# A change to a kernel

A Trainium2 kernel in raw Bass. Each change is traced through the code before it is run; then its result is given, and at the end why.

## The inputs

From the reference program:

~~~python
D_MODEL = 2048
BATCH = 1
SEQ = 256
DEPTH = 1
CHUNK = 64
D_CONV = 1024
CONV_WIDTH = 31
N_HEADS = 16
HEAD_DIM = 64
D_ATTN = N_HEADS * HEAD_DIM
IDX_HEADS = 16
IDX_DIM = 64
TOPK_MAX = 256
Q_BLOCK = 128
N_BRANCH = 2
D_FF = -(-8 * D_MODEL // (3 * 256)) * 256
EPS = 1e-6
SZ_GLU = 2 * D_CONV
SZ_IQ = IDX_HEADS * IDX_DIM
SZ_GATE = N_BRANCH * D_MODEL
OFF_1 = SZ_GLU
OFF_2 = OFF_1 + D_ATTN
OFF_3 = OFF_2 + D_ATTN
OFF_4 = OFF_3 + D_ATTN
OFF_5 = OFF_4 + SZ_IQ
OFF_6 = OFF_5 + IDX_DIM
OFF_7 = OFF_6 + IDX_HEADS
D_IN = OFF_7 + SZ_GATE
MIX_WIDTH = D_MODEL
ATTN_WIDTH = MIX_WIDTH // 2
CONV_WIDTH_2 = MIX_WIDTH - ATTN_WIDTH
N_HEADS_2 = 8
HEAD_DIM_2 = ATTN_WIDTH // N_HEADS_2
QK_DIM = HEAD_DIM_2 // 2
CONV_K = 3
D_FF_2 = ((8 * D_MODEL + 3 * 256 - 1) // (3 * 256)) * 256
N_BUCKETS = 32
MAX_DISTANCE = 128
NORM_EPS = 1e-6
SUBLN_EPS = 1e-5
IN_COLS = 3 * ATTN_WIDTH + 3 * CONV_WIDTH_2
_drawn_inputs = setup_inputs
def setup_inputs(seed=0):
    out = dict(first_inputs(seed))
    for name, value in second_inputs(seed + 1).items():
        if name != "x":
            out[name + "_2"] = value
    return out
def setup_inputs(seed=0):
    import zlib
    import numpy as np
    out = dict(_drawn_inputs(seed))
    spreads = {}
    factors = {'b_conv_ln': 5.285,
     'g_post_ffn': 2.715,
     'lambda_q2_2': 8.0,
     'lambda_k2_2': 8.0,
     'lambda_q1_2': 8.0,
     'lambda_k1_2': 8.0,
     'subln_gain_2': 2.93}
    for name, (base, spread) in spreads.items():
        noise = np.random.default_rng([zlib.crc32(name.encode()), seed]).standard_normal(out[name].shape)
        drawn = base * np.exp(spread * noise) if base else spread * noise
        out[name] = __import__('jax').numpy.asarray(drawn.astype(out[name].dtype))
    for name, factor in factors.items():
        out[name] = (out[name] * factor).astype(out[name].dtype)
    return out
~~~

## The kernel

This version passes the check below. Parts that the changes do not touch are left out, as marked.

~~~python
from collections import namedtuple
import numpy as np
import concourse.bass as bass
from concourse import mybir
T = 256
D = 2048
KW = 31
FCUT = [(0, 24), (24, 20)]
NRAW = 4
NSPL = 3
AHEAD = 2
ACTK = 24
FIRST = [10, 11, 0, 2, 1, 3, 8, 4, 5, 6]
Unit = namedtuple("Unit", "kind src off kt n tag value")
Piece = namedtuple("Piece", "unit half kt n chunk ks")
# ... lines 16 to 37 left out
        self.before = None
class Plan:
    def __init__(self):
        self.units, self.pieces, self.chunks = [], [], []
        self.ada_at, self.mark = {}, {}
        self.later, self.owed, self.turn = [], 0.0, 0
        self.ada_no = {}
        self.count = {"ACT": 0, "DVE": 0}
        self.last_of = {}
    def ada(self, queue, n):
        for tag in [queue.pop(0) for _ in range(min(n, len(queue)))]:
            self.ada_no[tag] = len(self.ada_no) + 1
            self.ada_at.setdefault(len(self.pieces), []).append(len(self.units))
            self.units.append(Unit("ada", "w_ada", (tag[0] * 16 + tag[1]) * 128 * 2048, 4, 512, tag, self.ada_no[tag]))
    def chunk(self, kind, j, x, by, st=None, first=True, last=True, apart=False, evictions=2):
        if st is None:
            st = self.turn
            self.turn ^= 1
        ch = Chunk(kind, j, x, st, first, last, apart, by)
        ch.before = self.last_of.get(st) if first else None
        self.chunks.append(ch)
        if last:
            for _ in range(evictions):
                self.count[by] += 1
                ch.emptied.append(self.count[by])
            self.last_of[st] = ch
        return ch
    def mm(self, ch, src, off, kt, n, k0, share=0.0):
        for half in range(2):
            h = kt // 2
            ch.p1 = len(self.pieces)
            ch.p0 = ch.p1 if ch.p0 is None else ch.p0
            self.pieces.append(Piece(len(self.units), half, h, n, ch, range(k0 + half * h, k0 + half * h + h)))
        self.units.append(Unit("mm", src, off, kt, n, None, None))
        self.owed += share
        if self.owed >= 1:
            self.owed -= 1
            self.ada(self.later, 1)
    def three(self, chs, src, blocks):
        order = [(ch, half) for half in range(2) for ch in chs]
        for i, c in enumerate(blocks):
            for half in range(2):
                ch, h = order[2 * i + half]
                ch.p1 = len(self.pieces)
                ch.p0 = ch.p1 if ch.p0 is None else ch.p0
                self.pieces.append(Piece(len(self.units), half, 2, 512, ch, range(2 * h, 2 * h + 2)))
            self.units.append(Unit("mm", src, c * 4 * 128 * 2048, 4, 512, None, None))
            yield i
# ... lines 86 to 91 stand in the diff
    p = Plan()
    early = [(w, c) for c in range(16) for w in (1, 0)]
    p.later += [(2, c) for c in range(16)]
    p.later += [(w, c) for w in (4, 3) for c in range(16)]
    p.ada(early, 4)
    three = [p.chunk("first0", 0, "h", "ACT", st=0, first=True, last=False)]
    three += [p.chunk("part", (0, n), "h", "ACT", st=3 if n % 2 else 1) for n in (1, 2)]
    for i in p.three(three, "w_in", FIRST[:3]):
        p.ada(early, 2)
    for j in range(4):
        for n, c in enumerate(FIRST):
            if (j, n) in [(0, 0), (0, 1), (0, 2)]:
                continue
            if n == 0:
                ch = p.chunk("first0", j, "h", "ACT", st=0, first=j == 0, last=j == 3)
            else:
                ch = p.chunk("part", (j, n), "h", "ACT" if j == 0 else "DVE", st=3 if n % 2 else 1)
            p.mm(ch, "w_in", (c * 4 + j) * 128 * 2048, 4, 512, 4 * j)
            p.ada(early if j < 3 else p.later, int(n < (8 if j else 9)))
    p.here("kiwi")
    p.mm(p.chunk("kiwi", 0, "h", "ACT", evictions=1), "w_kiwi", 0, 16, 80, 0)
    p.here("k1")
    p.cols(p.chunk("k1", 0, "h", "ACT"), "w_in", 7, range(4), 4)
    p.cols(p.chunk("v1", 0, "h", "ACT"), "w_in", 9, range(4), 4)
    p.here("ga")
    for j in range(4):
        p.cols(p.chunk("ga", j, "h", "ACT"), "w_in", 16 + j, range(4), 4, 0.45)
    p.here("gc")
    for j in range(4):
        p.cols(p.chunk("gc", j, "h", "ACT"), "w_in", 12 + j, range(4), 4, 0.6)
    p.here("attn")
    for j in range(4):
        p.cols(p.chunk("attn", j, "at", "DVE"), "w_attn_out", j, range(2), 2, 0.75)
    p.here("conv")
    for j in range(4):
        p.cols(p.chunk("conv", j, "ct", "DVE"), "w_conv_out", j, range(2), 2, 0.5)
    p.here("wo")
    for j in range(4):
        p.cols(p.chunk("wo", j, "mix", "DVE", apart=j == 3), "w_o", j, range(4), 4, 0.9)
    assert not p.later
    p.later += [(5, c) for c in range(16)]
# ... lines 133 to 140 stand in the diff
        p.cols(p.chunk("v2", j, "g0", "ACT"), "w_in_2", 4 + j, range(4), 4)
    p.here("conv2")
    for j in range(2):
        p.cols(p.chunk("gatec2", j, "g0", "ACT"), "w_in_2", 8 + j, range(4), 4)
        p.cols(p.chunk("hc2", j, "g0", "DVE"), "w_in_2", 10 + j, range(4), 4)
        p.cols(p.chunk("gateb2", j, "g0", "ACT"), "w_in_2", 6 + j, range(4), 4)
    p.here("out2")
    for c in (0, 2):
        two = []
        for d in range(2):
            two.append(p.chunk("out2a", c + d, "at2", None, last=False))
            p.cols(two[d], "w_out_2", c + d, range(2), 4)
        for d in range(2):
            ch = p.chunk("out2c", c + d, "ct2", "DVE", st=two[d].st, first=False, apart=c + d == 3)
            p.cols(ch, "w_out_2", c + d, range(2, 4), 4)
    plan_ffn(p, 1, "_2")
    p.here("end")
    return p
def plan_ffn(p, layer, ext):
# ... lines 160 to 165 stand in the diff
            p.cols(ch, "w_up" + ext, f0 // 4 + c, range(4), 4, 0.25)
        p.here(f"down{layer}{part}")
        for j in range(4):
            ch = p.chunk("down", (layer, part, j), f"a{layer}{part}", "DVE" if part else "ACT", apart=part == 1 and j == 3)
            p.cols(ch, "w_down" + ext, j, range(f0 // 4, (f0 + fn) // 4), 11, 0.25)
class Steps:
    def __init__(self, nc, name, steps):
        self.sem = nc.alloc_semaphore(name)
        self.value = {s: i + 1 for i, s in enumerate(steps)}
        self.n = 0
    def __call__(self, *step):
        return self.sem, self.value[step if len(step) > 1 else step[0]]
    def one(self, *step):
        self.n += 1
        assert self(*step)[1] == self.n, (step, self.n)
        return self.sem, 1
class Waits:
    def __init__(self, engine):
        self.engine, self.passed = engine, {}
    def wait_ge(self, sem, value):
        if self.passed.get(sem.name, 0) < value:
            self.passed[sem.name] = value
            self.engine.wait_ge(sem, value)
class Lane:
    def __init__(self):
        self.jobs, self.n = [], 0
    def begin(self, slot, job):
        self.n += 1
        self.jobs.append([slot, self.n, job])
    def slot(self, s):
        for job in sorted(j for j in self.jobs if j[0] <= s):
            try:
                while job[0] <= s:
                    job[0] = s + next(job[2])
            except StopIteration:
                self.jobs.remove(job)
def build(nc, A):
    f32 = mybir.dt.float32
    f32r = mybir.dt.float32r
    ALU = mybir.AluOpType
    ACT = mybir.ActivationFunctionType
    AX = mybir.AxisListType
    NEG = -1.0e30
    OUTSIDE = -3.0e38
    TAKEN = -3.4e38
    EPS = 1e-6
    LAM0 = 0.8 - 0.6 * float(np.exp(-0.3 * 0))
    P = make_plan()
    M = P.mark
# ... lines 215 to 287 left out
    def cols(n):
        spare[0] += n
        assert spare[0] <= 256
        return STT[:, spare[0] - n:spare[0]]
    ss1, rr1, eps1 = cols(2), cols(2), cols(1)
    m8 = [[cols(8) for _ in range(2)] for _ in range(2)]
    att_mx, att_sm, att_rc = [[[cols(4) for _ in range(2)] for _ in range(2)] for _ in range(3)]
    rr_res = [cols(2) for _ in range(4)]
    rr_mod = cols(2)
    xx, xm_sum, mm_sum, lin = [cols(2) for _ in range(4)]
    xm, mm = cols(8), cols(8)
# ... lines 299 to 318 left out
    emptied = {"ACT": S("act_emptied"), "DVE": S("dve_emptied")}
# ... lines 320 to 322 left out
    R = range
# ... lines 324 to 367 left out
    late = [(3, 0), (3, 1)]
    times = [steps(f"times{n}_dve", [(j, t) for j in R(3) for t in R(2)] + late) for n in R(4)]
# ... lines 370 to 413 left out
    last_of = dict(zip((ch.p1 for ch in aparts), range(4)))
    def chunk_of(kind, j):
        return next(ch for ch in P.chunks if ch.kind == kind and ch.j == j and ch.last)
    def empty(kind, j, t):
        ch = chunk_of(kind, j)
# ... lines 419 to 431 left out
    XS = {"h": (HTh, HTl), "g0": (HTh, HTl), "f0": (HTh, HTl), "f1": (HTh, HTl), "mix": (HTh, HTl), "at": (ATh, ATl),
          "at2": (ATh, ATl), "ct": (CTh, CTl), "ct2": (CTh, CTl), "a00": (ACTh, ACTl), "a01": (ACTh, ACTl),
          "a10": (ACTh, ACTl), "a11": (ACTh, ACTl)}
    def wait_hi(w, x, k):
# ... lines 436 to 446 left out
        elif x == "g0":
# ... lines 448 to 457 left out
    def wait_lo(w, x, k):
# ... lines 459 to 469 left out
        elif x == "g0":
# ... lines 471 to 493 left out
    SEL0 = M["kiwi"] + 4
    ATT0 = M["kiwi"] + 19
# ... lines 496 to 499 left out
    GT_SLOT = [M["conv"] + 6, M["down01"] - 2]
    B0, B1, B2, B3 = M["ffn00"], M["in2"], M["ffn10"], M["end"]
    DIF0 = M["conv2"] - 12
# ... lines 503 to 508 left out
    def turn_slot(n, part, c):
        last = c == FCUT[part][1] // 4 - 1
        return M[f"ffn{n}{part}"] + 16 * c + 17, 4 if last else 2
# ... lines 512 to 517 left out
    def sync(e):
        w = Waits(e)
        def load(i):
            u = P.units[i]
            if i >= NRAW:
                old = P.units[i - NRAW]
                if old.kind == "mm":
# ... lines 525 to 549 left out
    def tensor(e):
        w = Waits(e)
        lane = Lane()
# ... lines 553 to 556 left out
        def piece(s):
            pc = P.pieces[s]
            ch = pc.chunk
# ... lines 560 to 587 left out
        def half(s, *ts):
            pc = P.pieces[s]
            ch = pc.chunk
# ... lines 591 to 730 left out
                w.wait_ge(*cv_dve("inv"))
                w.wait_ge(*att_dve[1]("lo", 3))
            transposes(b, MIX[:, t, cs(j)], 4).then_inc(*mt_pe.one(j, t))
            yield 1
        def modulated(q):
            bs = part_banks(q)
            if q == 0:
                w.wait_ge(*row_dve(0, 3))
                w.wait_ge(*mt_dve(3, 1))
            elif q >= 2:
                w.wait_ge(*part_act[0](4 * (q - 2) + 3))
                w.wait_ge(*m_dve("lo", 4 * (q - 2) + 2))
            else:
                w.wait_ge(*mt_dve(3, 1))
            for t in R(2):
                w.wait_ge(*res_dve[0](f"dg{t}"))
                w.wait_ge(*res_dve[0](q, t))
                for i, c in enumerate(R(4 * q, 4 * q + 4, 2)):
                    for j in R(2):
                        o = 256 * j + 128 * t
                        m = e.matmul(bs[i][:, o:o + 128], X[:, t, (c + j) * 128:(c + j) * 128 + 128], stg[5][:, tk(t)],
                                     start=True, stop=True)
                    if t:
                        m.then_inc(*part_pe[0].one(c))
        def gained(n, q):
            bs = part_banks(q)
            if q >= 2:
                w.wait_ge(*part_act[n](4 * (q - 2) + 3))
                w.wait_ge(*g_dve[n](4 * (q - 2) + 3))
            elif n == 1:
                w.wait_ge(*row_dve(1, 3))
            else:
                w.wait_ge(*c2_dve("inv"))
                w.wait_ge(*gated("g", 1, 1))
                for t in R(2):
                    w.wait_ge(*dif_dve[t]("ev1"))
            for t in R(2):
                w.wait_ge(*res_dve[n](q, t))
                for i, c in enumerate(R(4 * q, 4 * q + 4, 2)):
                    for j in R(2):
                        o = 256 * j + 128 * t
                        m = e.transpose(bs[i][:, o:o + 128], X[:, t, (c + j) * 128:(c + j) * 128 + 128], ident[:, :])
                    if t:
                        m.then_inc(*part_pe[n].one(c))
        def norm_parts(n):
# ... lines 776 to 785 stand in the diff
                w.wait_ge(*(gated(*TJ2[i - 1]) if TJ2[i - 1][0] == "g" else t2_act(*TJ2[i - 1])))
            else:
                w.wait_ge(*g_dve[1](11))
                w.wait_ge(*part_act[1](11))
            if name in "qk":
                w.wait_ge(*empty(name + "2", j, t))
                src = stg[[0, 2, 4, 0][2 * (name == "k") + j] + t]
            elif name == "u":
                w.wait_ge(*empty("hc2", j, t))
                src = stg[2 + t]
            else:
                w.wait_ge(*empty("gateb2", j, t))
                src = stg[4 + t]
            transposes(bank[4], src, 4).then_inc(*t2_pe.one(name, j, t))
            yield 1
        def differ(t):
            nk = 128 * (t + 1)
            b = {k: bank[dif_bank(t, k)] for k in ("L0", "L1", "TR", "PV", "OT0", "OT1")}
            w.wait_ge(*t2_act("k", 1, 1))
            w.wait_ge(*g_dve[1](15))
            w.wait_ge(*part_act[1](15))
            for g in R(4):
                if g:
                    w.wait_ge(*dif_act[t]("o", g - 1))
                if t == 0:
                    w.wait_ge(*dif_act[1]("cp", g))
                elif g:
                    w.wait_ge(*dif_dve[0]("l3", g - 1))
                for r in R(4):
                    hh = 4 * g + r
                    base = 64 * (hh % 2)
                    o = b[f"L{r % 2}"][:, r // 2 * 256:r // 2 * 256 + nk]
                    i = e.matmul(o, qT[base:base + 64, hh // 2, tk(t)], kT[base:base + 64, hh // 2, 0:nk],
                                 start=True, stop=True)
                i.then_inc(*dif_pe[t].one("L", g))
                yield 5
                w.wait_ge(*dif_dve[t]("w1", g))
                for r in R(2):
                    for p in R(t + 1):
                        o = r * (t + 1) + p
                        i = e.transpose(b["TR"][:, o * 128:o * 128 + 128], SS[t][:, 2 * r, p * 128:p * 128 + 128],
                                        ident[:, :])
                i.then_inc(*dif_pe[t].one("TR", g))
                yield 2
                w.wait_ge(*dif_act[t]("cp", g))
                for j in R(2):
                    if g >= 2 * j:
                        w.wait_ge(*empty("v2", j, 1))
                for r in R(2):
                    h = 2 * g + r
                    for p in R(t + 1):
                        o = r * (t + 1) + p
                        i = e.matmul(b["PV"][:, r * 128:r * 128 + 128], stg[t][:, o * 128:o * 128 + 128],
                                     VV[:, p, h * 128:h * 128 + 128], start=p == 0, stop=p == t)
                i.then_inc(*dif_pe[t].one("PV", g))
                yield 3
            w.wait_ge(*dif_dve[t]("norm"))
            w.wait_ge(*dif_act[t]("o", 3))
            w.wait_ge(*dif_dve[0]("l3", 3))
            for g in R(2):
                if g:
                    w.wait_ge(*dif_dve[t]("ev0"))
                transposes(b[f"OT{g}"], O2[:, t, cs(g)], 4).then_inc(*dif_pe[t].one(f"OT{g}"))
                yield 1
        def conv2_sum():
            w.wait_ge(*c2_act("sq"))
            w.wait_ge(*dif_dve[0]("ev1"))
            for c in R(8):
                i = e.matmul(bank[7][:, 0:T], ones[:, :], sq[:, c, :], start=c == 0, stop=c == 7)
            i.then_inc(*c2_pe.one("sum"))
            yield 1
        c_row()
        for c in R(0, 10, 2):
            xt(c)
        lane.begin(3, xts())
        w.wait_ge(*pro_act("csil", 3))
        lane.begin(GT_SLOT[0] + 1, gt_row(0))
        lane.begin(GT_SLOT[1] + 1, gt_row(1))
        lane.begin(24, bias_rows())
        for n in R(len(TJ)):
            lane.begin(TJ_SLOT[n], t_job(n))
        lane.begin(SEL0, select())
        for t in R(2):
            lane.begin(ATT0 + 5 * (t == 0), attend(t))
        lane.begin(SUM0, conv_sums())
        for j in R(4):
            for t in R(2):
                lane.begin(M["conv"] + 4 * j + 6 + t, mix_t(j, t))
# ... lines 874 to 887 stand in the diff
        def copy(dst, src, scale=1.0):
            return e.activation(dst, src, ACT.Copy, scale=scale)
        def split(p):
            src, hi, lo = piece_aps(p)
            arrived(w, P.pieces[p].unit)
            if p >= NSPL:
                w.wait_ge(pe_done, p - NSPL + 1)
            copy(hi, src).then_inc(hi_done, 1)
        def square(junk, src, out):
            return e.activation(junk, src, ACT.Square, accum_out=out)
        def evict(ch, ts=R(2)):
            for t in ts:
                B = bank[2 * ch.st + t]
                if ch.kind == "first0":
                    w.wait_ge(*summed(ch, t))
                    copy(stg[4 + t][:, :], B[:, :]).then_inc(emptied["ACT"], 1)
                elif ch.kind == "part" and ch.j[0] == 0:
                    n = ch.j[1]
                    w.wait_ge(*summed(ch, t))
                    if n >= 7:
                        w.wait_ge(*xt_pe(14))
                    copy(PART[n - 1][:, t, :] if n < 7 else X[:, t, cs(n - 7)], B[:, :]).then_inc(emptied["ACT"], 1)
                elif ch.kind == "kiwi" and t == 0:
                    w.wait_ge(*summed(ch, t))
                    w.wait_ge(*tj_pe("qi0", 1))
                    copy(stg[4][0:80, 0:T], bank[2 * ch.st][0:80, 0:T]).then_inc(emptied["ACT"], 1)
                elif ch.kind == "k1":
                    w.wait_ge(*summed(ch, t))
                    w.wait_ge(*tj_pe("ki"))
                    copy(stg[4 + t][:, :], B[:, :]).then_inc(emptied["ACT"], 1)
                elif ch.kind == "v1":
                    w.wait_ge(*summed(ch, t))
                    copy(VV[:, t, cs(1)], B[:, :]).then_inc(emptied["ACT"], 1)
                elif ch.kind in ("ga", "gc"):
                    w.wait_ge(*summed(ch, t))
                    if ch.kind == "ga":
                        w.wait_ge(*tj_pe("k0", 1))
                        dst = MIX
                    else:
                        for u in R(2):
                            w.wait_ge(*att_pe[u]("PV", 3))
                        dst = GC
                    e.activation(dst[:, t, cs(ch.j)], B[:, :], ACT.Tanh, scale=0.5).then_inc(emptied["ACT"], 1)
                elif ch.kind in ("wo", "out2c"):
                    n = final[ch.kind]
# ... lines 933 to 947 left out
                elif ch.kind == "gate":
# ... lines 949 to 960 left out
                elif ch.kind == "down":
                    n, _, j = ch.j
                    w.wait_ge(emptied["DVE"], ch.emptied[t])
# ... lines 964 to 972 left out
                elif ch.kind in ("q2", "k2", "gateb2", "gatec2"):
# ... lines 974 to 1150 left out
        res_sq = [0, 0, 0, 0]
        def row_squares(j, t):
            w.wait_ge(*rows_of(0, j, t))
            if (j, t) == (0, 0):
                w.wait_ge(*cv_dve("norm", 1))
            else:
                w.wait_ge(*mm_act(*JT[JT.index((j, t)) - 1]))
            e.activation(junk[:, 0:512], FO[:, t, cs(j)], ACT.Square, scale=D ** -0.5,
                         accum_out=mm[:, 4 * t + j:4 * t + j + 1]).then_inc(*mm_act.one(j, t))
        def rows_job(j):
            for t in R(2):
                row_squares(j, t)
            yield 1
        def xt_copy(c):
            w.wait_ge(*xt_pe(c))
            copy(pair(xT, c), bank[4 + c // 2 % 2][:, :]).then_inc(*xt_act.one(c))
        def xts():
            xt_copy(10)
            xt_copy(12)
            yield 2
            xt_copy(14)
            yield 1
        def sqrt_table():
            w.wait_ge(*pro_dve("ones"))
            e.activation(LC[:, 7:8], ones[:, 0:1], ACT.Sqrt)
            yield 1
        def residual(n, t):
            evict(aparts[n], (t,))
            if n == 0 and t:
                root(0, rr_mod[:, 0:1], res_dve[0]("quad0"), "mroot0")
            root(n, rr_res[n][:, t:t + 1], res_dve[n](f"mean{t}"), f"root{t}")
            if n == 0:
                row_squares(3, t)
                if t:
                    root(0, rr_mod[:, 1:2], res_dve[0]("quad1"), "mroot1")
        def modulated(q):
            bs = part_banks(q)
            for i, c in enumerate(R(4 * q, 4 * q + 4, 2)):
                w.wait_ge(*part_pe[0](c))
                for j in R(2):
                    w.wait_ge(pe_done, M["ffn00"])
                    e.activation(HTh[:, c + j, :], bs[i][:, j * T:j * T + T], ACT.Identity, bias=MB[:, 1, c + j:c + j + 1],
                                 scale=MA[:, 1, c + j:c + j + 1]).then_inc(*part_act[0].one(c + j))
        def norm_modulated():
            w.wait_ge(*ada_mod(4, 3))
# ... lines 1196 to 1202 stand in the diff
                bs = part_banks(q)
                for i, c in enumerate(R(4 * q, 4 * q + 4, 2)):
                    w.wait_ge(*part_pe[n](c))
                    w.wait_ge(pe_done, (B0, B1, B2)[n] if n == 1 else M["out2"])
                    for j in R(2):
# ... lines 1208 to 1218 stand in the diff
            w.wait_ge(*f_turn[n](part, c, 15))
            if c == 0:
                w.wait_ge(pe_done, M[f"ffn{n}{part}"])
            copy(ACTh[:, 4 * c:4 * c + 4, :], FT[:, :, :]).then_inc(*f_act[n].one(part, c))
            yield 1
        def t2_job(i):
            name, j, t = TJ2[i]
            w.wait_ge(*t2_pe(name, j, t))
            dst, skip = {"q": (qT, 0), "k": (kT, 0), "u": (u2T, 2)}[name]
            copy(dst[:, 4 * j:4 * j + 4, skip + t * 128:skip + t * 128 + 128], tri(bank[4][:, :], 4)).then_inc(
                *t2_act.one(name, j, t))
            yield 1
        def differ(t):
            nk = 128 * (t + 1)
            b = {k: bank[dif_bank(t, k)] for k in ("TR", "PV", "OT0", "OT1")}
            for g in R(4):
                par = g % 2
                yield 2
                w.wait_ge(*dif_dve[t]("max", g))
                for r in R(4):
                    e.activation(SS[t][:, r, 0:nk], SS[t][:, r, 0:nk], ACT.Exp, bias=att_mx[t][par][:, r:r + 1],
                                 accum_out=att_sm[t][par][:, r:r + 1]).then_inc(*dif_act[t].one(f"e{r}", g))
                yield 3
                w.wait_ge(*dif_pe[t]("TR", g))
                if g:
                    w.wait_ge(*dif_act[t]("sq1", g - 1))
                else:
                    w.wait_ge(*t2_pe("k", 1, 1))
                n = 256 * (t + 1)
                copy(stg[t][:, 0:n], b["TR"][:, 0:n]).then_inc(*dif_act[t].one("cp", g))
                yield 2
                w.wait_ge(*dif_pe[t]("PV", g))
                if g == 0:
                    w.wait_ge(*res_dve[1](3, 1))
                ov = O2[:, t, g * 256:g * 256 + 256]
                copy(ov, b["PV"][:, 0:256]).then_inc(*dif_act[t].one("o", g))
                w.wait_ge(*dif_act[t]("o", g))
                for r in R(2):
                    square(stg[t][:, r * 128:r * 128 + 128], ov[:, r * 128:r * 128 + 128],
                           LS[:, 8 * t + 2 * g + r:8 * t + 2 * g + r + 1]).then_inc(*dif_act[t].one(f"sq{r}", g))
                yield 3 if g < 3 else 1
            w.wait_ge(*dif_dve[t]("mean"))
            e.activation(LS[:, 8 * t:8 * t + 8], LS[:, 8 * t:8 * t + 8], ACT.Sqrt).then_inc(*dif_act[t].one("root"))
            yield 1
            for g in R(2):
# ... lines 1264 to 1292 left out
        e.activation(rr1, ss1, ACT.Sqrt, bias=eps1, scale=1.0 / D).then_inc(*pro_act.one("root"))
        w.wait_ge(*pro_pool("ident"))
        w.wait_ge(*pro_dve("inv"))
        for t in R(2):
            e.activation(stg[4][:, tk(t)], ident[:, :], ACT.Identity, scale=rr1[:, t:t + 1]).then_inc(
                *pro_act.one(f"dg{t}"))
        for c in R(0, 10, 2):
            xt_copy(c)
        split(0)
        for _ in first_h(0):
            pass
        split(1)
        for j, s in enumerate((17, 37, 57)):
            lane.begin(s, first_h(j + 2))
        lane.begin(3, xts())
        lane.begin(9, exp_lambda())
        lane.begin(24, bias_rows())
        for n in R(len(TJ)):
            lane.begin(TJ_SLOT[n], t_job(n))
        for j in R(2):
            for t in R(2):
                lane.begin(69 + 4 * j, u_tanh(j, t))
        lane.begin(SEL0, select())
        for t in R(2):
            lane.begin(ATT0 + 5 * (t == 0), attend(t))
        lane.begin(CONV0, conv_products())
        lane.begin(SUM0 + 2, conv_act())
        lane.begin(SUM0 + 2, row_load("g_post_mix", *[att_dve[t]("l3", 3) for t in R(2)], cv_dve(KW - 1, 1, 0)))
        for j in R(4):
            for t in R(2):
                lane.begin(M["conv"] + 4 * j + 6 + t, mix_t(j, t))
        lane.begin(M["wo"] + 4, x_again())
        lane.begin(GT_SLOT[0], gt_diagonals(0))
        lane.begin(GT_SLOT[1], gt_diagonals(1))
        for j in R(3):
            lane.begin(M["wo"] + 8 * j + 13, rows_job(j))
        for b in (B0, B1, B2, B3):
            lane.begin(b - 6, sqrt_table())
        lane.begin(B0, norm_modulated())
        lane.begin(B1, norm_gained(1))
        lane.begin(B2, norm_gained(2))
        lane.begin(M["down00"], row_load("g_post_ffn", res_dve[0](3, 1)))
        for n in R(2):
            for part, c in f_items:
                at_slot, ops = turn_slot(n, part, c)
# ... lines 1338 to 1344 stand in the diff
        lane.begin(M["out2"] + 8, row_load("norm_mix_post_2", res_dve[1](3, 1), dif_pe[0]("OT1"), dif_pe[1]("OT1")))
        lane.begin(M["down10"], row_load("norm_ffn_post_2", res_dve[2](3, 1)))
        for s in R(NP + 1):
            if s in last_of:
                for t in R(2):
                    residual(last_of[s], t)
            if s - 1 in last_of:
                lane.slot(s)
            if s == 2:
                for _ in first_h(1):
                    pass
            if s + AHEAD < NP:
                split(s + AHEAD)
            if s - 1 in ends and s - 1 not in last_of:
                evict(ends[s - 1])
            if s - 1 not in last_of:
                lane.slot(s)
    def vector(e):
        w = Waits(e)
        lane = Lane()
        M_, A_, S_ = ALU.mult, ALU.add, ALU.subtract
        def stt(dst, a, s, b, op0, op1):
            return e.scalar_tensor_tensor(dst, a, s, b, op0, op1)
        def low(p):
            src, hi, lo = piece_aps(p)
            w.wait_ge(hi_done, p + 1)
            e.tensor_tensor(lo, src, r32(hi), S_).then_inc(lo_done, 1)
        def ada(i):
            which, c = P.units[i].tag
            layer = which // 3
            out = (MB, MA, GTC)[which % 3][:, layer, c:c + 1]
            src = flat(i)
            arrived(w, i)
            w.wait_ge(*pro_act("csil", 3))
            w.wait_ge(vec_in, 16)
            e.tensor_tensor_reduce(src, src, CB[:, :], 1.0, vec("bada", which * 16 + c), M_, A_, out).then_inc(ada_done, 1)
        def mod(which, j):
            js = MA[:, 1, 4 * j:4 * j + 4]
            w.wait_ge(*ada_of(which, 4 * j + 3))
            stt(js, js, 1.0, vec("g2", 4 * j, 4), A_, M_).then_inc(*ada_mod.one(which, j))
        def mod_job(which, j):
            mod(which, j)
            yield 1
        def lambda_full():
            w.wait_ge(*pro_act("exp"))
# ... lines 1390 to 1409 left out
        def times_row(n, j, t, src):
# ... lines 1411 to 1414 left out
            if n in (0, 2):
                dst = (FO if n == 0 else FO2)[:, t, cs(j)]
                if n == 0:
                    w.wait_ge(pe_done, M["conv"])
# ... lines 1419 to 1421 left out
                e.tensor_tensor(dst, src, GPB[:, cs(j)], M_).then_inc(emptied["DVE"], 1)
            else:
                e.tensor_tensor(src, src, GPB[:, cs(j)], M_).then_inc(*times[n].one(j, t))
        def late(n, t):
            if n in (0, 2):
                times_row(n, 3, t, bank[2 * chunk_of("wo" if n == 0 else "out2c", 3).st + t][:, :])
            else:
                times_row(n, 3, t, FO[:, t, cs(3)])
        def evict(ch, ts=R(2)):
            for t in ts:
                B = bank[2 * ch.st + t][:, :]
                if ch.kind == "part" and ch.j[0]:
# ... lines 1434 to 1437 left out
                    e.tensor_tensor(VV[:, t, 0:512] if (j, n) == (3, 6) else pt, B, pt, A_).then_inc(emptied["DVE"], 1)
                elif ch.kind == "attn":
                    w.wait_ge(*summed(ch, t))
                    w.wait_ge(*empty("ga", ch.j, t))
                    stt(MIX[:, t, cs(ch.j)], MIX[:, t, cs(ch.j)], 1.0, B, A_, M_).then_inc(emptied["DVE"], 1)
                elif ch.kind == "conv":
                    w.wait_ge(*summed(ch, t))
                    w.wait_ge(*empty("gc", ch.j, t))
                    stt(GC[:, t, cs(ch.j)], GC[:, t, cs(ch.j)], 1.0, B, A_, M_).then_inc(emptied["DVE"], 1)
                    w.wait_ge(emptied["DVE"], ch.emptied[t])
# ... lines 1448 to 1452 left out
                elif ch.kind == "up":
# ... lines 1454 to 1462 left out
                    m.then_inc(emptied["DVE"], 1)
                elif ch.kind == "down" and ch.j[1]:
# ... lines 1465 to 1467 left out
                    e.tensor_tensor(FO[:, t, cs(j)], B, FO[:, t, cs(j)], A_).then_inc(emptied["DVE"], 1)
                elif ch.kind == "hc2":
                    w.wait_ge(*summed(ch, t))
                    w.wait_ge(*empty("gatec2", ch.j, t))
                    stt(stg[2 + t][:, :], B, RR[:, t:t + 1], stg[2 + t][:, :], M_, M_).then_inc(emptied["DVE"], 1)
            if ch.kind == "down" and ch.j[1] and ch.j[2] < 3:
                for t in R(2):
                    w.wait_ge(emptied["DVE"], ch.emptied[t])
                    times_row(2 * ch.j[0] + 1, ch.j[2], t, FO[:, t, cs(ch.j[2])])
        def gate_done(n, part, c, t):
            return empty("gate", (n, part, c), t)
# ... lines 1479 to 1645 left out
        def square_mean(t):
# ... lines 1647 to 1650 left out
            e.tensor_reduce(mm_sum[:, c], mm[:, 4 * t:4 * t + 4], AX.X, A_).then_inc(*rd.one(f"msum{t}"))
# ... lines 1652 to 1655 left out
            w.wait_ge(*xx_dve("mean"))
            stt(rr_mod[:, c], lin[:, c], rr_res[0][:, c], xx[:, c], M_, A_).then_inc(*rd.one(f"quad{t}"))
        def residual(n, t):
            rr = rr_res[n][:, t:t + 1]
            if n % 2:
                evict(aparts[n], (t,))
            if (n, t) == (3, 1):
                add(3, 1, 0)
            mean(n, rr, n, t, sq_act[n](3, t), "")
            if t == 0 or n == 0:
                late(n, t)
            if (n, t) == (3, 1):
                add(3, 2, 0)
            if n == 0:
                cross(3, t)
            inverse(n, rr, t, "")
            if n == 0:
                square_mean(t)
            if (n, t) == (3, 1):
                late(3, 1)
                add(3, 3, 0)
            add(n, 0, t)
            if n == 0:
                diagonal(t)
        def diagonal(t):
            inverse(0, rr_mod[:, t:t + 1], t, "m")
            w.wait_ge(*res_dve[0](f"minv{t}"))
            w.wait_ge(*cv_act("hi", 7))
            e.tensor_scalar(stg[5][:, tk(t)], ident[:, :], rr_mod[:, t:t + 1], None, M_).then_inc(
                *res_dve[0].one(f"dg{t}"))
        def norm_modulated():
            for q in R(4):
                bs = part_banks(q)
                for i, c in enumerate(R(4 * q, 4 * q + 4, 2)):
                    sg = stg[c // 2 % 4]
                    w.wait_ge(*part_act[0](c + 1))
                    if c >= 8:
                        w.wait_ge(*m_dve("lo", c - 8))
                    else:
                        w.wait_ge(*sq_act[0](3, 1))
                    for j in R(2):
                        e.tensor_scalar(sg[:, j * T:j * T + T], bs[i][:, j * T:j * T + T], MA[:, 1, c + j:c + j + 1],
                                        MB[:, 1, c + j:c + j + 1], M_, A_).then_inc(*m_dve.one("full", c + j))
                    w.wait_ge(*m_dve("full", c + 1))
                    e.tensor_tensor(pair(HTl, c), sg[:, :], r32(pair(HTh, c)), S_).then_inc(*m_dve.one("lo", c))
# ... lines 1701 to 1707 stand in the diff
                add(n, 1, t)
# ... lines 1709 to 1715 stand in the diff
                for i, c in enumerate(R(4 * q, 4 * q + 4, 2)):
                    w.wait_ge(*part_act[n](c + 1))
# ... lines 1718 to 1725 stand in the diff
                inverse(n, RR[:, 2 * n - 2 + t:2 * n - 1 + t], t, "m")
        def turned(n, part, c, ops):
            before = f_items.index((part, c)) - 1
            for t in R(2):
                w.wait_ge(*empty("up", (n, part, c), t))
            if before >= 0:
                w.wait_ge(*f_act[n](*f_items[before]))
                w.wait_ge(*f_dve[n](*f_items[before]))
            elif n:
                w.wait_ge(*c2_dve("lo", 6))
                w.wait_ge(*sq_act[2](3, 1))
            else:
                w.wait_ge(*m_dve("lo", 14))
                w.wait_ge(*sq_act[0](3, 1))
            for i in R(16):
                f, k = slice(32 * (i // 4), 32 * (i // 4) + 32), slice(32 * (i % 4), 32 * (i % 4) + 32)
                src = SG[k, :, :].rearrange("p t (b c) -> p t b c", b=4)[:, :, :, f]
                dst = FT[f, :, :].rearrange("p b (t c) -> p t b c", t=2)[:, :, :, k]
                e.transpose(dst, src).then_inc(*f_turn[n].one(part, c, i))
                if i % ops == ops - 1:
                    yield 1
            yield 1
            hs = slice(4 * c, 4 * c + 4)
            w.wait_ge(*f_act[n](part, c))
            e.tensor_tensor(ACTl[:, hs, :], FT[:, :, :], r32(ACTh[:, hs, :]), S_).then_inc(*f_dve[n].one(part, c))
            yield 1
        def differ(t):
            nk = 128 * (t + 1)
            b = {k: bank[dif_bank(t, k)] for k in ("L0", "L1", "OT0", "OT1")}
            dd = dif_dve[t]
            k0 = 128 * (1 - t)
            for g in R(4):
                par = g % 2
                rc = att_rc[t][par]
                w.wait_ge(*dif_pe[t]("L", g))
                w.wait_ge(bt_in, 16)
                for r in R(4):
                    src = b[f"L{r % 2}"][:, r // 2 * 256:r // 2 * 256 + nk]
                    stt(SS[t][:, r, 0:nk], src, 0.125, BT[:, 2 * g + r // 2, k0:k0 + nk], M_, A_).then_inc(
                        *dd.one(f"l{r}", g))
                w.wait_ge(*dd("l3", g))
                e.tensor_reduce(att_mx[t][par], SS[t][:, :, 0:nk], AX.X, ALU.max, negate=True).then_inc(*dd.one("max", g))
                yield 3
                w.wait_ge(*dif_act[t]("e3", g))
                e.reciprocal(rc, att_sm[t][par]).then_inc(*dd.one("rec", g))
# ... lines 1771 to 1800 left out
        def pad2():
            w.wait_ge(pe_done, B1)
# ... lines 1803 to 1826 left out
        def conv2():
# ... lines 1828 to 1861 left out
        for j in R(4):
            lane.begin(M["wo"] + 28, mod_job(4, j))
# ... lines 1864 to 1872 left out
        for j in R(4):
            for t in R(2):
                lane.begin(M["conv"] + 4 * j + 6 + t, mix_t(j, t))
        lane.begin(GT_SLOT[0] + 1, scale_row(0))
        lane.begin(GT_SLOT[1] + 1, scale_row(1))
        for j in R(3):
            lane.begin(M["wo"] + 8 * j + 12, cross_job(j))
        lane.begin(B0, norm_modulated())
        lane.begin(B1, norm_gained(1))
# ... lines 1882 to 1886 left out
        lane.begin(B1 + 10, pad2())
        for t in R(2):
            lane.begin(DIF0 + 7 * (t == 0), differ(t))
        for j in R(2):
            lane.begin(M["conv2"] + 24 * j + 19, taps(4 * j))
            for t in R(2):
                lane.begin(T2_SLOT["g"] + 24 * j + 1 + t, gate_t(j, t))
        lane.begin(M["out2"] + 5, conv2())
# ... lines 1895 to 1916 left out
    def gpsimd(e):
# ... lines 1918 to 1927 left out
        w.wait_ge(pe_done, M["k1"])
# ... lines 1929 to 1931 left out
        w.wait_ge(pe_done, B1)
# ... lines 1933 to 1945 left out
def arrays_of(inp):
# ... lines 1947 to 1975 left out
    for i, two in zip(FIRST[:3], [(a[:, :2], b[:, :2]), (c[:, :2], a[:, 2:]), (b[:, 2:], c[:, 2:])]):
        blocks[4 * i] = np.concatenate(two, axis=1)
    out["w_kiwi"] = w_in[:, 6144:6224].reshape(16, 128, 80).transpose(1, 0, 2).reshape(-1)
    out["w_in_2"] = tiles(g["w_in_2"][0])
    for n in ("w_conv_out", "w_attn_out", "w_o", "w_gate", "w_up", "w_down"):
        out[n] = tiles(g[n][0])
    out["w_out_2"] = tiles(g["w_out_2"][0])
    for n in ("w_gate", "w_up", "w_down"):
# ... lines 1984 to 2001 left out
~~~

## The check

Each version is built for the chip and then run in the instruction-level simulator with its race detector on. The run must end, and the outputs must be finite and agree with the reference within bounds. A version can fail by a data race, a semaphore race, a deadlock, NaN or inf, wrong values, a read of memory that it has not written, or a refusal by the build. The simulator fills memory that was never written with NaN and refuses most reads of bytes that still belong to an earlier tile.

## Change 1, to the kernel above

~~~diff
--- before.py
+++ after.py
@@ -86,6 +86,10 @@
     def cols(self, ch, src, c, kgs, nkg, share=0.0):
         for i, g in enumerate(kgs):
             self.mm(ch, src, (c * nkg + g) * 128 * 2048, 4, 512, 4 * i, share)
+    def two(self, chs, srcs, nkg):
+        for g in range(nkg):
+            for ch, (src, c) in zip(chs, srcs):
+                self.mm(ch, src, (c * nkg + g) * 128 * 2048, 4, 512, 4 * g)
     def here(self, name):
         self.mark[name] = len(self.pieces)
 def make_plan():
@@ -133,8 +137,7 @@
     plan_ffn(p, 0, "")
     assert not p.later
     p.here("in2")
-    for j in range(2):
-        p.cols(p.chunk("q2", j, "g0", "ACT"), "w_in_2", j, range(4), 4)
+    p.two([p.chunk("q2", j, "g0", "ACT") for j in range(2)], [("w_in_2", j) for j in range(2)], 4)
     for j in range(2):
         p.cols(p.chunk("k2", j, "g0", "ACT"), "w_in_2", 2 + j, range(4), 4)
     for j in range(2):
@@ -160,6 +163,11 @@
     for part, (f0, fn) in enumerate(FCUT):
         p.here(f"ffn{layer}{part}")
         for c in range(fn // 4):
+            if part == 0 and c == 0:
+                chs = [p.chunk("gate", (layer, 0, 0), f"f{layer}", "ACT"), p.chunk("up", (layer, 0, 0), f"f{layer}", "DVE")]
+                p.two(chs, [("w_gate" + ext, 0), ("w_up" + ext, 0)], 4)
+                p.owed += 1.0
+                continue
             ch = p.chunk("gate", (layer, part, c), f"f{layer}", "ACT")
             p.cols(ch, "w_gate" + ext, f0 // 4 + c, range(4), 4)
             ch = p.chunk("up", (layer, part, c), f"f{layer}", "DVE")
@@ -776,10 +784,9 @@
             for q in R(4):
                 if n == 0:
                     modulated(q)
-                    yield 2 if q else 1
                 else:
                     gained(n, q)
-                    yield 1
+                yield 4 if q else 2
         def t2_job(i):
             name, j, t = TJ2[i]
             if i:
@@ -874,14 +881,16 @@
         for n, b in enumerate((B0, B1, B2)):
             lane.begin(b, norm_parts(n))
         for i, (name, j, t) in enumerate(TJ2):
-            lane.begin(T2_SLOT[name] + (24 if name in "ug" else 8) * j + 1 + t, t2_job(i))
+            lane.begin(t2_slot(name, j, t), t2_job(i))
         for t in R(2):
             lane.begin(DIF0 + 7 * (t == 0), differ(t))
         lane.begin(M["out2"] + 5, conv2_sum())
         for s in R(NP):
             lane.slot(s)
             piece(s)
-    T2_SLOT = {"q": B1 + 8, "k": B1 + 24, "u": M["conv2"] + 16, "g": M["conv2"] + 24}
+    T2_SLOT = {"q": B1 + 14, "k": B1 + 24, "u": M["conv2"] + 16, "g": M["conv2"] + 24}
+    def t2_slot(name, j, t):
+        return T2_SLOT[name] + {"q": 2, "k": 8, "u": 24, "g": 24}[name] * j + 1 + t
     def scalar(e):
         w = Waits(e)
         lane = Lane()
@@ -1196,7 +1205,7 @@
             w.wait_ge(*ada_of(3, 15))
             for q in R(4):
                 modulated(q)
-                yield 2 if q else 1
+                yield 4 if q else 2
         def norm_gained(n):
             gain = "g3" if n == 1 else "g4"
             for q in R(4):
@@ -1208,11 +1217,9 @@
                         e.activation(HTh[:, c + j, :], bs[i][:, j * T:j * T + T], ACT.Identity,
                                      scale=vec(gain, c + j)).then_inc(*part_act[n].one(c + j))
                 yield 1
-            for q in R(4):
                 for t in R(2):
                     res_square(n, q, t)
-                if q % 2:
-                    yield 1
+                yield (1, 3, 3, 1)[q]
             for t in R(2):
                 root(n, RR[:, 2 * n - 2 + t:2 * n - 1 + t], res_dve[n](f"mmean{t}"), f"mroot{t}")
         def turned(n, part, c):
@@ -1338,7 +1345,7 @@
                 lane.begin(at_slot + 16 // ops, turned(n, part, c))
         for i, (name, j, t) in enumerate(TJ2):
             if name != "g":
-                lane.begin(T2_SLOT[name] + (24 if name == "u" else 8) * j + 1 + t, t2_job(i))
+                lane.begin(t2_slot(name, j, t), t2_job(i))
         for t in R(2):
             lane.begin(DIF0 + 7 * (t == 0), differ(t))
         lane.begin(M["out2"] + 3, conv2_act())
@@ -1701,7 +1708,7 @@
                 if q < 3:
                     for t in R(2):
                         add(0, q + 1, t)
-                yield 2 if q else 1
+                yield 4 if q else 2
         def norm_gained(n):
             gain = "g3" if n == 1 else "g4"
             for t in R(2):
@@ -1709,7 +1716,7 @@
             for q in R(4):
                 if 1 <= q < 3:
                     for t in R(2):
-                        if q + 1 == 3 and t == 1:
+                        if n == 1 and q + 1 == 3 and t == 1:
                             late(n, 1)
                         add(n, q + 1, t)
                 bs = part_banks(q)
@@ -1718,8 +1725,9 @@
                     for j in R(2):
                         stt(HTl[:, c + j, :], bs[i][:, j * T:j * T + T], vec(gain, c + j), r32(HTh[:, c + j, :]), M_,
                             S_).then_inc(*g_dve[n].one(c + j))
-                yield 1
-            yield 2
+                if n == 2 and q == 0:
+                    late(n, 1)
+                yield (2, 4, 4, 2)[q]
             for t in R(2):
                 mean(n, RR[:, 2 * n - 2 + t:2 * n - 1 + t], 4 + n, t, res_act[n](3, t), "m")
             for t in R(2):
~~~

### Trace

1. Hunks in order.
- `two`: a plan method that issues unit g of each chunk alternately.
- `in2`: the q2 chunks j=0,1 interleave, touching banks 0–3.
- `plan_ffn`: gate/up c=0 of part 0 interleave; `p.owed += 1.0` replaces four 0.25 shares.
- PE `norm_parts`: yields become 2, 4, 4, 4.
- T2 slots: q starts at `B1 + 14` with step 2; `t2_slot` is used on PE and ACT.
- ACT `norm_modulated`: yields. ACT `norm_gained`: squares move into the q loop.
- DVE `norm_modulated`: yields. DVE `norm_gained`: `late(2,1)` moves to q=0; yields (2,4,4,2).

2. Plan and k order. `mm` with kt=4 makes two pieces of two k each. From B: pieces 0,1 are chunk A with k0–3; 2,3 are chunk B with k0–3; 4–7 use k4–7; 8–11 use k8–11; 12–15 use k12–15. Chunk A ends at B+13, B at B+15. The total stays 16 pieces, so every later mark is unchanged. `p0`/`p1` are set per piece, as in `three` and the out2 pairs, which already interleave chunks.

3. `owed`. Does an ada unit get lost? `two` calls `mm` with share 0. With remainder r below 1 on entry, owed becomes r+1 after `continue`. The next `mm` (gate c=1, share 0.0) meets `if self.owed >= 1` and emits one ada. From there owed is r, as before. Layer 0 shares total 11 + 11 = 22 for sixteen tags, so `assert not p.later` holds. Only the first ada shifts, by one unit; the last, needed by `GT_SLOT[1]` near `down01`, does not. If r were already 1 or more, `two`'s own first `mm` would emit, which is harmless. In layer 1 the queue is empty and `min(n, len(queue))` is 0.

4. PE production against consumption. The lane runs before `piece(s)`. `norm_parts` begins at B: q0 at B, q1 at B+2, q2 at B+6, q3 at B+10. Needs are k4–7 at B+4, k8–11 at B+8, k12–15 at B+12. Each part is issued two slots ahead. The printed waits inside `gained(2)` (`part_act[n](3)`, `g_dve[n](3)`) refer to q0, produced at ACT and DVE slot B.

5. Is there a cycle through ACT's split? At slot s, `split(s + 2)` waits `pe_done` ≥ s, so pieces through s−1. At B+2 it needs pieces 0,1 (q0, done at slot B). At B+6 it needs pieces through 5 (k4–7, from slot B+2). At B+10 it needs pieces through 9 (k8–11, from B+6). Each q is evicted on ACT before the first split that needs it. ACT `norm_modulated` has slots 0,2,6,10. ACT `norm_gained`: q0 at 0, squares at 1; q1 at 2, squares at 3; q2 at 6, squares at 7; q3 at 10, squares at 11; roots at 12. So the three engines agree on q.

6. Residual adds. `gained(q)` waits `res_dve[n](q, t)`. DVE `norm_gained`: add 1 and q0 at B; add 2 and q1 at B+2; add 3 and q2 at B+6; q3 at B+10; mean at B+12. PE asks for add 2 at B+6 and add 3 at B+10. ACT squares of q=3 run at 11, mean at DVE 12, root at ACT 12, inverse at DVE 12. Does ACT 12 hang? `split(14)` needs piece 11, k10–11, from slot 6; its low half belongs to an earlier DVE slot, though the DVE main loop is left out. Modulated: DVE issues add q+1 at the end of q, hence add 1 at B0, add 2 at B0+2, add 3 at B0+6. These precede PE's use.

7. The second chunk now opens at B+2, not B+8. Which banks must be free? States alternate, so chunk B takes the state of the apart chunk just ended. At B0 the predecessor is wo 3: `if t == 0 or n == 0: late(n, t)` empties both halves in `residual`, before B0. At B1 it is down 3: `if n % 2: evict(aparts[n], (t,))` empties both halves in `residual`. At B2 it is out2c 3: `late(2,0)` is in `residual`, but `late(2,1)` reads bank t=1 and increments `emptied["DVE"]` only in `norm_gained`. In the old place (q=2, now slot B2+6) PE piece B2+2 would wait on it while q1, q2 wait on later PE work: a cycle.

8. The new line `if n == 2 and q == 0: late(n, 1)` puts it at slot B2. Its DVE predecessors at B2 are add(2,1,t) and q0, which waits `part_act[2](3)`; ACT obtains that from PE `gained(2,0)` at slot B2, before any piece of the up chunk. So the late row does not depend on piece B2+2, and the cycle is cut. Order of increments: `late` counts out2c 3, t=1, after t=0 and before the first up eviction, matching `ch.emptied`. The condition `n == 1 and q + 1 == 3` keeps `late(1,1)` before add(1,3,1); for n=2 it is earlier still. ACT's read of that bank occurs in its `residual`; the waits in `times_row` are partly left out, but the call itself is unchanged.

9. Step order of semaphores. `res_act` still receives squares in q, t order, then the mroots; `part_act`, `g_dve`, `m_dve` keep their own order, so `one` raises no assertion. The `emptied` counts for q2 (ACT, j=0 then 1) follow the eviction order, at ACT slots B1+14 and B1+16. Gate c=0 is evicted at 14, up at DVE after piece 15.

10. T2 slots. q: j=0 at 15,16; j=1 at 17,18; k at 25,26,33,34. PE (q,0,0) at 15 waits `empty("q2",0,0)`, evicted at ACT slot 14, which follows the RR inverse at DVE 12. (q,1,0) at 17 waits the eviction at slot 16. PE and ACT use the same function, so the chain on `t2_act` of the preceding job resolves slot by slot. Bank 4 was last a part bank in q2, and the first job waits `g_dve[1](11)`, `part_act[1](11)`. k2_0 opens at 16, after q2_0's bank is emptied at 14. `t2_slot` is defined beside `T2_SLOT`, which `tensor` already uses from the enclosing scope.

11. Longer lifetimes. PE reads the diagonal in `stg[5]` until B0+10 and DVE writes `stg[0..3]` until B0+10. The gate eviction sits at B0+14 and needs piece 13 summed; the Trainium skill states that matmuls complete in program order, so modulated(3) is finished by then. `turned(0)` at 17 waits `m_dve("lo", 14)` and `up` empty. HTh overwrites keep `pe_done` waits of `B1` and `M["out2"]`.
The squares now run at ACT slots 1, 3, 7 and 11; the buffer they scratch into and its waits are in left-out lines.

12. PSUM. Two open groups use different banks (2·st+t), so the skill's warning that a second `first_mm` in one bank × quadrant clears another group's bits is not met. Part banks are in the upper four, guarded by the printed waits.

13. Weighing. No fault is found. The riskiest new access is the up chunk's matmul at B2+2 into the out2c 3 bank; the moved `late(n, 1)` at q=0 closes it. Residual risk lies in the unseen `res_square` scratch and the DVE main loop. The forecast is a pass.

Verdict before the run: it passes the check (chance of passing: 84 in 100).

### Result

The version passed the check. It also gave the right result on a Trainium2 chip.

## Why change 1 passed

A near version deadlocked:

~~~text
DeadlockException: Deadlock detected!
simulate(): machine quiescent with 53 timeline(s) still parked — deadlock:
  core 0 I-1234: parked on SemWait { wait: SyncWait { sync_type: semaphore, id: 115, ant_name: Some("hi_done"), wait_mode: sem_ge_imm, wait_value: Some(624), wait_reg: None }, receive_overhead_ns: 0 }
  core 0 I-18726: parked on SemWait { wait: SyncWait { sync_type: semaphore, id: 120, ant_name: Some("dve_emptied"), wait_mode: sem_ge_imm, wait_value: Some(120), wait_reg: None }, receive_overhead_ns: 29 }
~~~

From that version to this one:

~~~diff
--- before.py
+++ after.py
@@ -1717,5 +1717,5 @@
                 if 1 <= q < 3:
                     for t in R(2):
-                        if q + 1 == 3 and t == 1:
+                        if n == 1 and q + 1 == 3 and t == 1:
                             late(n, 1)
                         add(n, q + 1, t)
@@ -1726,4 +1726,6 @@
                         stt(HTl[:, c + j, :], bs[i][:, j * T:j * T + T], vec(gain, c + j), r32(HTh[:, c + j, :]), M_,
                             S_).then_inc(*g_dve[n].one(c + j))
+                if n == 2 and q == 0:
+                    late(n, 1)
                 yield (2, 4, 4, 2)[q]
             for t in R(2):
~~~

The place most likely to break is the bank of the last `out2c` chunk. The up chunk that opens layer 1's feed-forward reuses that state. Its first piece is 620, since `M["ffn10"]` counts to 618. That piece needs both halves emptied, and `late(2, 1)` empties the second.

The count of DVE evictions is 54 (`part`) + 8 (`attn`) + 8 (`conv`) + 8 (`wo`) + 22 (`up`) + 8 (`down`) + 4 (`hc2`) + 8 (`out2c`) = 120. This is the `dve_emptied` value in the message, so the parked I-18726 is likely PE at piece 620.

The near version ran `late` under `if q + 1 == 3 and t == 1:`, at slot 624. With piece 620 stuck, `pe_done` stays at 620. `w.wait_ge(pe_done, p - NSPL + 1)` then holds ACT at `split(623)`. DVE's `low(623)` waits for `hi_done` 624 and, though DVE's main loop is left out, is taken to stand before the late row in DVE's order. The message names no engine, so I-1234 may be that wait or another engine's wait for the same value. PE, ACT and DVE close a cycle.

`if n == 2 and q == 0:` moves the row to slot 618, behind work that needs no part of piece 620. The rule comes from the code's waits and in-order queues; the message's two values match it.

The trace in hindsight. The forecast was right; steps 7 and 8 decided it.

Step 7 is false in one clause: "q1, q2 wait on later PE work". q1's parts are issued by PE's lane in slot 620, before `piece(620)`, and ACT copies them at its own slot 620. q2's parts do come after piece 620 in PE's order, but the late row stood ahead of DVE's waits for q2. The blocked wait is `hi_done` 624, because `split(623)` needs `pe_done` at 621. The cycle itself was real.

The near version's deadlock confirms that cycle, and the pass confirms step 8. The pass also settles, for the simulator, step 11's doubt about the squares' scratch buffer. Steps 9 and 11 (`res_square`), 10 and 12 (`part_banks`), and DVE's main loop in step 6 rested on left-out lines.

To carry over. When chunks are interleaved so that a later one opens its bank earlier, find the increment that empties that bank. Check that it is issued before any work on its engine that needs, through the split-ahead limit, the piece waiting for it.
